# A change to a kernel

A Trainium2 kernel in Tile for eight cores. Each change is traced through the code before it is run; then its result is given, and at the end why.

## The inputs

From the reference program:

~~~python
D_MODEL = 2048
BATCH = 1
SEQ = 256
DEPTH = 1
CHUNK = 64
LEFT_CHUNKS = 8
BAND = (LEFT_CHUNKS + 1) * CHUNK
MEM_LEN = 256
A_HEADS = 16
A_HEAD_DIM = 64
A_WIDTH = A_HEADS * A_HEAD_DIM
MAX_REL = 128
B_HEADS = 16
QK_NOPE = 128
QK_ROPE = 64
V_HEAD = 128
Q_LORA = 512
KV_LORA = 512
ROPE_THETA = 10000.0
B_WIDTH = B_HEADS * V_HEAD
Q_BLOCK = 128
X_HEADS = 4
X_HEAD_DIM = D_MODEL // X_HEADS
D_FF = 5504
N_BRANCH = 2
IN_SPLITS = (A_WIDTH, 2 * A_WIDTH, 3 * A_WIDTH, 3 * A_WIDTH + Q_LORA,
             3 * A_WIDTH + Q_LORA + KV_LORA + QK_ROPE)
IN_COLS = 3 * A_WIDTH + Q_LORA + KV_LORA + QK_ROPE + N_BRANCH * D_MODEL
ALPHA = (2.0 * DEPTH) ** 0.25
BETA = (8.0 * DEPTH) ** -0.25
LN_EPS = 1e-5
RMS_EPS = 1e-6
NEG_INF = -1e30
kernel_name = 'hybrid_chunked_mla_macaron_deepnorm'
~~~

The reference program's inputs, by name, type and shape, before any split over the cores:

~~~text
x: bfloat16 [1, 256, 2048]
mem: bfloat16 [1, 256, 2048]
ffn1_w_in: bfloat16 [1, 2048, 11008]
ffn1_w_out: bfloat16 [1, 5504, 2048]
ln_ffn1_g: bfloat16 [1, 2048]
ln_ffn1_b: bfloat16 [1, 2048]
w_in: bfloat16 [1, 2048, 8256]
gate_bias: bfloat16 [1, 4096]
rel_bias: bfloat16 [1, 16, 257]
q_a_norm: bfloat16 [1, 512]
w_q_b: bfloat16 [1, 512, 3072]
kv_a_norm: bfloat16 [1, 512]
w_kv_b: bfloat16 [1, 512, 4096]
w_o_a: bfloat16 [1, 1024, 2048]
w_o_b: bfloat16 [1, 2048, 2048]
w_out: bfloat16 [1, 2048, 2048]
ln_mix_g: bfloat16 [1, 2048]
ln_mix_b: bfloat16 [1, 2048]
mem_ln_g: bfloat16 [1, 2048]
mem_ln_b: bfloat16 [1, 2048]
w_xq: bfloat16 [1, 2048, 2048]
w_xkv: bfloat16 [1, 2048, 4096]
w_xo: bfloat16 [1, 2048, 2048]
ln_x_g: bfloat16 [1, 2048]
ln_x_b: bfloat16 [1, 2048]
ffn2_w_in: bfloat16 [1, 2048, 11008]
ffn2_w_out: bfloat16 [1, 5504, 2048]
ln_ffn2_g: bfloat16 [1, 2048]
ln_ffn2_b: bfloat16 [1, 2048]
~~~

## The kernel

This version passes the check below. Parts that the changes do not touch are left out, as marked.

~~~python
import numpy as np
import concourse.bass as bass
from concourse import mybir
BF = mybir.dt.bfloat16
F32 = mybir.dt.float32
F16 = mybir.dt.float16
I32 = mybir.dt.int32
ACT = mybir.ActivationFunctionType
ALU = mybir.AluOpType
AX = mybir.AxisListType
GROUPS = [list(range(8))]
ALL = ("core_a", "core_b", "hbm")
PAIRS = ("core_a", "core_b")
ALPHA = float(2.0 ** 0.25)
NEG = -1e30
D = 2048
def input_shard_spec():
    return {
        "ffn1_w_out": (None, ALL, None),
        "ffn2_w_out": (None, ALL, None),
        "rel_bias": (None, ALL, None),
        "w_q_b": (None, None, ALL),
# ... lines 23 to 30 left out
def _tables():
    inv = 1.0 / (10000.0 ** (np.arange(0, 64, 2, dtype=np.float32) / 64))
    ang = np.arange(256, dtype=np.float32)[:, None] * inv[None, :]
    cos, sin = np.cos(ang), np.sin(ang)
    rope = np.concatenate([cos, cos, -sin, sin], axis=1).astype(np.float32)
    p = np.arange(128)
    ident = np.eye(128, dtype=np.float32)
    flip = ident[::-1].copy()
    blk = (p[:, None] % 16 == p[None, :] % 16).astype(np.float32) / D
    return rope, np.concatenate([ident, flip, blk], axis=1)
def kernel(tc, ins, outs):
    nc = tc.nc
    out = outs[0]
    pe, act, dve, pool_e, sp = nc.tensor, nc.scalar, nc.vector, nc.gpsimd, nc.sync
    pid = sp.partition_id()
    rope_np, const_np = _tables()
    rope_d = nc.inline_tensor(rope_np, name="rope_tab")
    const_d = nc.inline_tensor(const_np, name="const_tab")
    window = []
    done = {}
    now = [0.0]
    dclk = [1.0]
    def arrive(key):
        done[key] = dclk[0] + 2.0
    def ld(dst, src):
        inst = sp.dma_start(out=dst, in_=src)
        w = 6 if len(window) < 24 else 2
        if len(window) >= w:
            tc.add_manual_dep(
                inst.ins,
                window[-w].ins.name,
                mybir.DependencyInfo(mybir.DependencyClass.Sync, mybir.DependencyReason.DATA),
                reason="load window",
            )
        window.append(inst)
        run_bytes = 2 * dst.shape[-1]
        slow = 1.0 if run_bytes >= 512 else 1.34 if run_bytes >= 256 else 1.8
        dclk[0] = max(dclk[0], now[0]) + float(np.prod(dst.shape)) * 2 / 330e3 * slow
        return inst
    with (
        tc.sbuf_pool(name="big", bufs=1) as wp,
        tc.sbuf_pool(name="rx", bufs=1) as rx,
        tc.sbuf_pool(name="cst", bufs=1) as cp,
        tc.sbuf_pool(name="tmp", bufs=2) as tp,
        tc.sbuf_pool(name="tmp1", bufs=1) as t1p,
        tc.psum_pool(name="acc", bufs=6) as pacc,
        tc.psum_pool(name="tps", bufs=2) as ptp,
        tc.tile_pool(name="dr", bufs=1, space=bass.MemoryType.DRAM) as drp,
    ):
        rs_rx = [rx.tile([128, 8, 258], F16, name=f"rs_rx{h}") for h in range(2)]
        h_all = [rx.tile([128, 8, 16, 16], F16, name=f"h_all{h}") for h in range(2)]
        lat_all = rs_rx
        o_all = [rx.tile([128, 8, 384], F16, name=f"o_all{h}") for h in range(2)]
        m_all = rx.tile([128, 8, 512], F16, name="m_all")
        f_rx = [m_all[:, :, bass.ts(h, 256)] for h in range(2)]
        h_lo = [o_all[h][:, :, 0:256] for h in range(2)]
        shared = [t[:] for t in (*rs_rx, *h_all, *o_all, m_all)]
        const_f = cp.tile([128, 384], F32, name="const_f")
        act.dma_start(out=const_f[:], in_=const_d[:, :])
        ident = cp.tile([128, 128], BF, name="ident")
        flip = cp.tile([128, 128], BF, name="flip")
        dve.tensor_copy(ident[:], const_f[:, 0:128])
        identh = cp.tile([128, 128], F16, name="identh")
# ... lines 94 to 97 left out
        xh = wp.tile([128, 2, D], BF, name="xh", tag="s8a")
        w1 = ins["ffn1_w_in"][0].rearrange("(k p) n -> p k n", p=128)
        w2 = ins["ffn2_w_in"][0].rearrange("(k p) n -> p k n", p=128)
        def ffn_in_tile(name, c, w, step=4):
            t = wp.tile([128, 4, 1392], BF, name=f"{name}{c}", tag=f"fi{c}")
            for kk in range(0, 4, step):
                ts = slice(kk, kk + step)
                ks = slice(4 * c + kk, 4 * c + kk + step)
                ld(t[:, ts, 0:704], w[:, ks, bass.ds(pid * 688, 704)])
                ld(t[:, ts, 704:752], w[:, ks, bass.ds(pid * 688 + 6144, 48)])
                ld(t[:, ts, 752:1392], w[:, ks, bass.ds(pid * 688 + 5504, 640)])
            return t
        def small(dst, src):
            dclk[0] += 0.25
            sp.dma_start(out=dst, in_=src)
        own_x = cp.tile([128, 2, 256], BF, name="own_x")
        own_m = cp.tile([128, 2, 256], BF, name="own_m")
        ln_gb = {}
        def load_gb(nm):
            t = cp.tile([128, 2, 256], BF, name=f"gb_{nm}")
            for i, c in enumerate(("g", "b")):
                v = ins[f"{nm}_{c}"][0]
                small(t[:, i, :], bass.AP(v.tensor, v.offset, [[256, 8], [0, 16], [1, 256]]))
            ln_gb[nm] = t
            pool_e.tensor_scalar(t[:, 0, :], t[:, 0, :], 0.0625, None, ALU.mult)
        gain_d = drp.tile([1024], BF, name="gain_d")
        lgb = cp.tile([128, 1], BF, name="lgb")
        lg = cp.tile([128, 1], F32, name="lg")
        gbias = cp.tile([128, 4], BF, name="gbias")
        gbh = cp.tile([128, 4], F32, name="gbh")
        ext = drp.tile([2, 384], BF, name="ext")
        rel = ins["rel_bias"][0]
        rel_s = cp.tile([2, 384], BF, name="rel_s")
        rel_f = cp.tile([2, 1], F32, name="rel_f")
        hank = cp.tile([128, 2, 2, 128], BF, name="hank")
        rope_t = cp.tile([128, 2, 128], F32, name="rope_t")
        def small0():
            for g in range(2):
                small(own_m[:, g, :], ins["mem"][0][bass.ts(g, 16), :].rearrange("t (c f) -> c t f", c=8))
            load_gb("mem_ln")
            arrive("small")
        def small1():
            small(rel_s[:, 0:257], rel[:, :])
            small(gain_d[0:512], ins["q_a_norm"][0])
            small(gain_d[512:1024], ins["kv_a_norm"][0])
            for i in range(2):
                small(
                    gbias[:, 2 * i : 2 * i + 2],
                    ins["gate_bias"][0][bass.ds(pid * 256 + 2048 * i, 256)].rearrange("(m p) -> p m", p=128),
                )
        def small2():
            for h in range(2):
                small(
                    own_x[:, h, :],
                    x[bass.ds(pid * 16 + 128 * h, 16), :].rearrange("t (c f) -> c t f", c=8),
                )
            small(lgb[:], gain_d[bass.ds(pid * 128, 128)].rearrange("(p o) -> p o", o=1))
            load_gb("ln_ffn1")
            dve.tensor_copy(lg[:], lgb[:])
            dve.tensor_scalar(gbh[:], gbias[:], 0.5, None, ALU.mult)
            dve.tensor_copy(rel_f[:], rel_s[:, 256:257])
            dve.tensor_scalar(rel_s[:, 257:384], rel_s[:, 129:256], 0.0, rel_f[:, 0:1], ALU.mult, ALU.add)
        def small3():
            small(ext[:], rel_s[:])
            load_gb("ln_mix")
        def small4():
            small(rope_t[:], rope_d[:, :].rearrange("(h p) f -> p h f", p=128))
            load_gb("ln_x")
            for hd in range(2):
                for far in range(2):
                    e = ext[hd : hd + 1, 0:128]
                    small(hank[:, hd, far, :], bass.AP(e.tensor, e.offset + 1 + 128 * far, [[1, 128], [1, 128]]))
            load_gb("ln_ffn2")
        w1i = []
        for c in range(4):
            for h in range(2):
                ld(xh[:, h, bass.ts(c, 512)], x[bass.ts(h, 128), bass.ts(c, 512)])
            w1i.append(ffn_in_tile("f1i", c, w1, 4 if c else 2))
            arrive(f"w1i{c}")
            (small0, small1, small2, small3)[c]()
        def up_slice(m):
            return slice(752 + 128 * m, 880 + 128 * m)
        fo_rem = cp.tile([128, D], BF, name="fo_rem")
        pool_e.memset(fo_rem[:], 0.0)
        def ffn_out_tiles(name):
            w = ins[name][0]
            tiles = []
            for k in range(5):
                t = wp.tile([128, D], BF, name=f"{name}{k}", tag=f"fo{k}")
                ld(t[:], w[bass.ts(k, 128), :])
                tiles.append(t)
            ld(fo_rem[0:48, :], w[640:688, :])
            return tiles + [fo_rem]
        w1o = ffn_out_tiles("ffn1_w_out")
        arrive("w1o")
        small4()
        xkv = ins["w_xkv"][0].rearrange("(k p) n -> p k n", p=128)
        wk = wp.tile([128, 16, 512], BF, name="wk", tag="s16")
        for q in range(4):
            ld(wk[:, bass.ts(q, 4), :], xkv[:, bass.ts(q, 4), bass.ds((pid // 2) * 512, 512)])
        arrive("wk")
        maskh = cp.tile([128, 128], BF, name="maskh")
        pool_e.memset(maskh[:], 0.0)
        pool_e.memset(maskh[0:64, 0:64], NEG)
        ones = cp.tile([128, 1], F32, name="ones")
        pool_e.memset(ones[:], 1.0)
        kaz, qaT, vaz, kpz, zg = [], [], [], [], []
        for h in range(2):
            t = cp.tile([128, 2, 128], F16, name=f"kaz{h}")
            pool_e.memset(t[:], 0.0)
            kaz.append(t)
            t = cp.tile([128, 2, 128], F16, name=f"vaz{h}")
            pool_e.memset(t[:], 0.0)
            vaz.append(t)
            qaT.append(cp.tile([128, 128], F16, name=f"qaT{h}"))
            kpz.append(cp.tile([128, 2, 128], F16, name=f"kpz{h}"))
            zg.append(cp.tile([128, 4, 128], F16, name=f"zg{h}"))
        def newton_rsqrt16(v, n, tag):
            y = tp.tile([128, n], F32, name="nw_y", tag=f"nw_y{tag}")
            dve.tensor_scalar(y[:].bitcast(I32), v.bitcast(I32), -0.5, 1597463007.0, ALU.mult, ALU.add)
            for off in (-3.0, -12.0):
                a = tp.tile([128, n], F32, name="nw_a", tag=f"nw_a{tag}")
                if n == 1:
                    dve.scalar_tensor_tensor(a[:], y[:], v, y[:], ALU.mult, ALU.mult)
                else:
                    dve.tensor_tensor(a[:], y[:], y[:], ALU.mult)
                    dve.tensor_tensor(a[:], a[:], v, ALU.mult)
                y2 = tp.tile([128, n], F32, name="nw_y", tag=f"nw_y{tag}")
# ... lines 226 to 228 left out
        def ln_core(tag, t, st, gb, dst, lo=None):
            junk = t1p.tile([128, 256], BF, name="ln_junk")
            act.activation(junk[:], t, ACT.Square, accum_out=st[:, 1:2])
            yield 0, 2.4, 0
            ps = ptp.tile([128, 2], F32, name="ln_ps", tag="tp")
            pe.matmul(ps[:], blk, st[:], start=True, stop=True)
            mv = t1p.tile([128, 2], F32, name="ln_mv", tag=f"ln_mv{tag}")
            dve.tensor_copy(mv[:], ps[:])
            nv = t1p.tile([128, 1], F32, name="ln_nv", tag=f"ln_nv{tag}")
            dve.scalar_tensor_tensor(nv[:], mv[:, 0:1], mv[:, 0:1], mv[:, 1:2], ALU.mult, ALU.subtract)
            v = t1p.tile([128, 1], F32, name="ln_v", tag=f"ln_v{tag}")
            dve.tensor_scalar(v[:], nv[:], -1.0, 1e-5, ALU.mult, ALU.add)
            u = t1p.tile([128, 256], F32, name="ln_u", tag=f"ln_u{tag}")
            dve.scalar_tensor_tensor(u[:], t, mv[:, 0:1], gb[:, 0, :], ALU.subtract, ALU.mult)
            yield 0.1, 1.2, 0
            y = newton_rsqrt16(v[:], 1, tag)
            yield 0, 0.9, 0
            if lo is None:
                dve.scalar_tensor_tensor(dst, u[:], y[:], gb[:, 1, :], ALU.mult, ALU.add)
            else:
                dve.scalar_tensor_tensor(u[:], u[:], y[:], gb[:, 1, :], ALU.mult, ALU.add)
                dve.tensor_copy(dst, u[:])
                dve.tensor_tensor(lo, u[:], dst, ALU.subtract)
            yield 0, 0.6 if lo is None else 1.2, 0
            return u
        def transpose_rows(dst, src):
            ps = ptp.tile([128, 2, 128], F16, name="tr_ps", tag="tp")
            for s in range(2):
                pe.transpose(ps[:, s, :], src[:, bass.ts(s, 128)], identh[:])
            for s in range(2):
                dve.tensor_copy(
                    dst.rearrange("f t (c s) -> f s c t", s=2)[:, s],
                    ps[:, s, :].rearrange("f (c t) -> f c t", t=16),
                )
# ... lines 263 to 266 left out
        ):
            sems = list(cc.sems)
            def gather(dst, src, pat="R p f -> S p R f"):
                sem = sems.pop()
                inc = cc.remote_dma_broadcast_einops(dst, src, remote_sem=sem, repeat=pat)
                cc.wait_inc(sem, inc, acquire=[dst])
                return sent(np.prod(src.shape) / 32768)
            def scatter(dst, src):
                sem = sems.pop()
                inc = cc.remote_dma_broadcast_einops(
                    dst, src, remote_sem=sem,
                    rearrange="R (S p) (c f) -> S (c p) R f", sizes=dict(p=16, c=8),
                )
                cc.wait_inc(sem, inc, acquire=[dst])
                return sent(1.0)
            def sent(size):
                wait = min(max(dclk[0] - now[0], 0.0), 3.0)
                dclk[0] = max(dclk[0], now[0]) + 1.46 * size
                return 1.2 + wait + 1.46 * size
            tasks = []
            def spawn(gen, rank=1):
                tasks.append([rank, now[0], gen, None])
            def run():
                while tasks:
                    live = []
                    for i, (rank, ready, _, need) in enumerate(tasks):
                        if need is not None:
                            if need not in done:
                                continue
                            ready = max(ready, done[need])
                        live.append((max(ready, now[0]), rank, i))
                    assert live, [t[3] for t in tasks]
                    when, _, i = min(live)
                    now[0] = when
                    task = tasks[i]
                    try:
# ... lines 303 to 306 left out
                    if isinstance(got, str):
                        task[3] = got
                    else:
                        now[0] += got[0]
                        task[0], task[1], task[3] = got[2], now[0] + got[1], None
            def hlo(hf, k):
                return h_lo[hf].rearrange("p r (t k) -> p r t k", k=16)[:, :, :, k]
            def hk(hf, k):
                return h_all[hf][:].rearrange("p r t k -> p (r t) k")[:, :, k]
            KO = (5, 0, 1, 2, 3, 4)
            resid = [cp.tile([128, 256], F32, name=f"resid{h}") for h in range(2)]
            def swiglu(dst, g_ps, u_ps, rows, n):
                th = tp.tile([128, n], F16, name="sw_th", tag="sw_th")
                act.activation(th[0:rows, :], g_ps, ACT.Tanh, scale=0.5)
                s = tp.tile([128, n], F32, name="sw_s", tag="sw_s")
                dve.scalar_tensor_tensor(s[0:rows, :], th[0:rows, :], 1.0, g_ps, ALU.add, ALU.mult)
                dve.tensor_tensor(dst, s[0:rows, :], u_ps, ALU.mult)
            aT = cp.tile([128, 6, 256], F16, name="aT")
            pool_e.memset(aT[:, 5, :], 0.0)
            def row_out(hf, lhs, wts, rank):
                part = tp.tile([128, D], F16, name="part")
                n = len(lhs)
                for c in range(4):
                    ps = pacc.tile([128, 512], F32, name="ro_ps", tag="acc")
                    for k in range(n):
                        pe.matmul(ps[:], lhs[k], wts[k][:, bass.ts(c, 512)], start=(k == 0), stop=(k == n - 1))
                    act.copy(part[:, bass.ts(c, 512)], ps[:])
                    yield n * 0.263, 0, rank
                yield 0, scatter(rs_rx[hf][:, :, 0:256], part[:]), 0
            def ln_stage(hf, scale, gb, last=False, split=False):
                rs = rs_rx[hf][:, :, 0:256]
                s1 = t1p.tile([128, 4, 256], F16, name="s1")
                dve.tensor_tensor(s1[:], rs[:, 0:4, :], rs[:, 4:8, :], ALU.add)
                s2 = t1p.tile([128, 2, 256], F16, name="s2")
                dve.tensor_tensor(s2[:], s1[:, 0:2, :], s1[:, 2:4, :], ALU.add)
                s3 = t1p.tile([128, 256], F16, name="s3")
                dve.tensor_tensor(s3[:], s2[:, 0, :], s2[:, 1, :], ALU.add)
                t = t1p.tile([128, 256], F32, name="ln_t", tag=f"ln_t{hf}")
                st = tp.tile([128, 2], F32, name="ln_st")
                dve.scalar_tensor_tensor(t[:], s3[:], scale, resid[hf][:], ALU.mult, ALU.add, accum_out=st[:, 0:1])
                hb = t1p.tile([128, 256], BF if last else F16, name="ln_hb", tag=f"ln_hb{hf}")
                lo = tp.tile([128, 256], F16, name="ln_lo") if split else None
                xn = yield from ln_core(hf, t[:], st, gb, hb[:], lo[:] if split else None)
                if last:
                    gather(f_rx[hf], hb[:].bitcast(F16))
                    return
                hT = tp.tile([128, 16, 16], F16, name="ln_hT")
                transpose_rows(hT[:], hb[:])
                lat = gather(h_all[hf][:].rearrange("p r t k -> p r (t k)"), hT[:].rearrange("p t k -> p (t k)"))
                r = resid[hf]
                if split:
                    lT = tp.tile([128, 16, 16], F16, name="ln_lT")
                    transpose_rows(lT[:], lo[:])
                    gather(h_lo[hf], lT[:].rearrange("p t k -> p (t k)"))
                    act.activation(r[:], xn[:], ACT.Copy, scale=ALPHA)
                else:
                    act.activation(r[:], hb[:], ACT.Copy, scale=ALPHA)
                yield 0.2, lat + 0.2, 1 + hf
            mT = cp.tile([128, 2, 16, 16], F16, name="mT")
            kxT = cp.tile([128, 4, 256], F16, name="kxT")
            vx = cp.tile([128, 2, 256], F16, name="vx")
            m_v = m_all[:].rearrange("p r (t k) -> p (r t) k", k=16)
            def mem_norm():
                yield "small"
                for g in range(2):
                    t = t1p.tile([128, 256], F32, name="ln_t", tag="ln_t0")
                    st = tp.tile([128, 2], F32, name="ln_st")
                    act.activation(t[:], own_m[:, g, :], ACT.Copy, accum_out=st[:, 0:1])
                    hb = t1p.tile([128, 256], F16, name="ln_hb", tag="ln_hb0")
                    yield from ln_core(0, t[:], st, ln_gb["mem_ln"], hb[:])
                    transpose_rows(mT[:, g], hb[:])
                lat = gather(m_all[:], mT[:].rearrange("p g t k -> p (g t k)"))
                for h in range(2):
                    act.activation(resid[h][:], own_x[:, h, :], ACT.Copy, scale=ALPHA)
                yield 0, lat, 3.5
                done["mem"] = now[0]
            def mem_kv():
                yield "mem"
                yield "wk"
                for m in range(4):
                    ps = pacc.tile([128, 256], F32, name="kx_ps", tag="acc")
                    for k in range(16):
                        pe.matmul(ps[:], wk[:, k, bass.ts(m, 128)], m_v[:, :, k], start=(k == 0), stop=(k == 15))
                        if k % 4 == 3:
                            yield 0.53, 0, 1.5
                    act.copy(kxT[:, m, :], ps[:])
                done["kx"] = now[0]
                yield "wv"
                for g in range(2):
                    ps = pacc.tile([128, 256], F32, name="vx_ps", tag="acc")
                    for k in range(16):
                        pe.matmul(ps[:], m_v[:, bass.ts(g, 128), k], W["wv"][:, k, :], start=(k == 0), stop=(k == 15))
                        if k % 4 == 3:
                            yield 0.53, 0, 1.5
                    act.copy(vx[:, g, :], ps[:])
                done["vx"] = now[0]
            xT = wp.tile([128, 16, 256], BF, name="xT", tag="s8b")
            wi = ins["w_in"][0].rearrange("(k p) n -> p k n", p=128)
            W = {}
            def ffn1():
                accs = [pacc.tile([128, 2, 256], F32, name=f"f1_{m}", tag="acc") for m in range(6)]
                def turn(c):
                    ps = ptp.tile([128, 4, 256], BF, name="xt_ps", tag="tp")
                    for kk in range(4):
                        for h in range(2):
                            pe.transpose(ps[:, kk, bass.ts(h, 128)], xh[:, h, bass.ts(4 * c + kk, 128)], ident[:])
                    act.copy(xT[:, 4 * c : 4 * c + 2, :], ps[:, 0:2])
                    dve.tensor_copy(xT[:, 4 * c + 2 : 4 * c + 4, :], ps[:, 2:4])
                turn(0)
                for c in range(4):
                    w = w1i[c]
                    yield f"w1i{c}"
                    def mm(kk, m):
                        k = 4 * c + kk
                        st, sp_ = (k == 0), (k == 15)
                        if m < 5:
                            pe.matmul(accs[m][:, 0, :], w[:, kk, bass.ts(m, 128)], xT[:, k, :], start=st, stop=sp_, skip_group_check=True)
                            pe.matmul(accs[m][:, 1, :], w[:, kk, up_slice(m)], xT[:, k, :], start=False, stop=sp_, skip_group_check=True)
                        else:
                            pe.matmul(accs[m][0:112, 0, :], w[:, kk, 640:752], xT[:, k, :], start=st, stop=sp_)
                    if c < 3:
                        for kk in range(4):
# ... lines 429 to 431 left out
                            if kk == 2:
                                turn(c + 1)
                        if c == 2:
                            load_wv()
                            load_vlk()
                            load_qk()
                    else:
                        for m in (5, 0, 1, 2, 3, 4):
                            for kk in range(4):
                                mm(kk, m)
                            if m < 5:
                                swiglu(aT[:, m, :], accs[m][:, 0, :], accs[m][:, 1, :], 128, 256)
                            else:
                                swiglu(aT[0:48, 5, :], accs[5][0:48, 0, :], accs[5][64:112, 0, :], 48, 256)
                            yield 1.05, 0, 1
                done["f1in"] = now[0]
                load_gate(0)
                load_gate(1)
                spawn(half(0), 1)
                spawn(half(1), 2)
            def load_wv():
                W["wv"] = wv = wp.tile([128, 16, 256], BF, name="wv", tag="s8a")
                for q in range(2):
                    ld(wv[:, bass.ts(q, 8), :], xkv[:, bass.ts(q, 8), bass.ds(pid * 256 + 2048, 256)])
                arrive("wv")
            def load_vlk():
                W["vlk"] = w_vlk = wp.tile([128, 16, 320], BF, name="w_vlk", tag="fi0")
                for q in range(2):
                    ks = bass.ts(q, 8)
                    ld(w_vlk[:, ks, 0:128], wi[:, ks, bass.ds(pid * 128 + 3072, 128)])
                arrive("lat")
                for q in range(2):
                    ks = bass.ts(q, 8)
                    ld(w_vlk[:, ks, 128:192], wi[:, ks, 4096:4160])
                    ld(w_vlk[:, ks, 192:320], wi[:, ks, bass.ds(pid * 128 + 2048, 128)])
                arrive("vlk")
            def load_qk():
                W["qk"] = w_qk = wp.tile([128, 16, 256], BF, name="w_qk", tag="fi1")
                for i in range(2):
                    for q in range(2):
                        ks = bass.ts(q, 8)
                        ld(w_qk[:, ks, bass.ts(i, 128)], wi[:, ks, bass.ds(pid * 128 + 1024 * i, 128)])
                arrive("qk")
            def load_gate(i):
                t = wp.tile([128, 16, 256], BF, name=f"wg{i}", tag=f"fi{2 + i}")
                for q in range(2):
                    ks = bass.ts(q, 8)
                    ld(t[:, ks, :], wi[:, ks, bass.ds(pid * 256 + 4160 + 2048 * i, 256)])
                W.setdefault("wg", []).append(t)
                arrive(f"wg{i}")
            def load_rest():
                yield "row1_1"
                W["wkvb"] = wkvb = wp.tile([128, 4, 512], BF, name="wkvb", tag="fo1")
                ld(wkvb[:], ins["w_kv_b"][0].rearrange("(k p) n -> p k n", p=128))
                W["wqb"] = wqb = wp.tile([128, 4, 384], BF, name="wqb", tag="fo2")
                ld(wqb[:], ins["w_q_b"][0].rearrange("(k p) n -> p k n", p=128))
                arrive("wb")
                W["woa"] = woa = wp.tile([128, 8, 256], BF, name="woa", tag="fo0")
                ld(woa[:], ins["w_o_a"][0].rearrange("(k p) n -> p k n", p=128))
                W["wob"] = []
                for q in range(2):
                    t = wp.tile([128, 8, 256], BF, name=f"wob{q}", tag=f"fo{3 + q}")
                    W["wob"].append(t)
                    ld(t[:], ins["w_o_b"][0].rearrange("(k p) n -> p k n", p=128)[:, bass.ts(q, 8), :])
                W["wout"] = wout = wp.tile([128, 2, D], BF, name="wout", tag="s8b")
                for q in range(2):
                    ld(wout[:, q, :], ins["w_out"][0].rearrange("(k p) n -> p k n", p=128)[:, q, :])
                arrive("wo")
                yield "kx"
                W["wxq"] = wxq = wp.tile([128, 16, 512], BF, name="wxq", tag="s16")
                for q in range(4):
                    ld(wxq[:, bass.ts(q, 4), :], ins["w_xq"][0].rearrange("(k p) n -> p k n", p=128)[:, bass.ts(q, 4), :])
                arrive("wxq")
                yield "vx"
                W["wxo"] = wxo = wp.tile([128, 2, D], BF, name="wxo", tag="s8a")
                for q in range(2):
                    ld(wxo[:, q, :], ins["w_xo"][0].rearrange("(k p) n -> p k n", p=128)[:, q, :])
                arrive("wxo")
                W["w2i"] = []
                for c, key in enumerate(("vlk1", "qk1", "g1", "g1")):
                    yield key
                    W["w2i"].append(ffn_in_tile("f2i", c, w2))
                    arrive(f"w2i{c}")
                yield "y1"
                W["w2o"] = ffn_out_tiles("ffn2_w_out")
                arrive("w2o")
            def rope(dst, src, hf, heads):
                tab = rope_t[:, hf, :]
                t1 = t1p.tile([128, heads, 64], F32, name="rp1")
                t2 = t1p.tile([128, heads, 64], F32, name="rp2")
                for i in range(heads):
                    s = src[:, bass.ts(i, 64)]
                    dve.tensor_tensor(t1[:, i, :], s, tab[:, 0:64], ALU.mult)
                    dve.tensor_tensor(t2[:, i, 0:32], s[:, 32:64], tab[:, 64:96], ALU.mult)
                    dve.tensor_tensor(t2[:, i, 32:64], s[:, 0:32], tab[:, 96:128], ALU.mult)
                dve.tensor_tensor(dst, t1[:].rearrange("p a b -> p (a b)"), t2[:].rearrange("p a b -> p (a b)"), ALU.add)
            def mixer_proj(hf):
                yield "lat"
                w_vlk = W["vlk"]
                lps = pacc.tile([128, 128], F32, name="lat_ps", tag="acc")
                for k in range(16):
                    pe.matmul(lps[:], w_vlk[:, k, 0:128], hk(hf, k), start=(k == 0), stop=False)
                yield 1.06, 0.4, 1 + 0.1 * hf
                for k in range(16):
                    pe.matmul(lps[:], w_vlk[:, k, 0:128], hlo(hf, k), start=False, stop=(k == 15))
                yield 1.06, 0, 1 + 0.1 * hf
                lat = tp.tile([128, 258], F16, name="lat")
                sq = t1p.tile([128, 128], F32, name="sq")
                act.activation(sq[:], lps[:], ACT.Square)
                dve.tensor_scalar(lat[:, 0:128], lps[:], lg[:], None, ALU.mult)
                dve.scalar_tensor_tensor(lat[:, 128:256], lps[:], lg[:], lat[:, 0:128], ALU.mult, ALU.subtract)
                spawn(proj_rest(hf), 1 + 0.1 * hf)
                yield 0, 0.6, 0
                sps = ptp.tile([128, 1], F32, name="ss_ps", tag="tp")
                pe.matmul(sps[:], sq[:], ones[:], start=True, stop=True)
                dve.tensor_copy(lat[:, 256:257].bitcast(BF), sps[:])
                dve.tensor_tensor(lat[:, 257:258].bitcast(BF), sps[:], lat[:, 256:257].bitcast(BF), ALU.subtract)
                yield 0.3, gather(lat_all[hf][:], lat[:]), 0
            def proj_rest(hf):
# ... lines 551 to 553 left out
                ps = pacc.tile([128, 2, 128], F32, name="qk_ps", tag="acc")
# ... lines 555 to 562 left out
                ps = pacc.tile([128, 192], F32, name="vlk_ps", tag="acc")
# ... lines 564 to 571 left out
                kp = tp.tile([128, 3, 64], F16, name="kp")
# ... lines 573 to 578 left out
                kps = ptp.tile([128, 2, 128], F16, name="kp_ps", tag="tp")
# ... lines 580 to 584 left out
            def gates(hf):
                yield "wg0"
                yield "wg1"
                ps = pacc.tile([128, 4, 128], F32, name="g_ps", tag="acc")
# ... lines 589 to 597 left out
            oT = [tp.tile([128, 3, 128], F16, name="oT") for _ in range(2)]
            knT, vB = [None, None], [None, None]
            def softmax(s_ps, n, scale, tag):
                mx = t1p.tile([128, 1], F32, name="sm_mx", tag=f"sm_mx{tag}")
                dve.tensor_reduce(mx[:], s_ps, AX.X, ALU.max, negate=True)
                if scale is not None:
                    m2 = t1p.tile([128, 1], F32, name="sm_m2", tag=f"sm_m2{tag}")
                    dve.tensor_tensor(m2[:], mx[:], scale, ALU.mult)
                    mx = m2
                p = t1p.tile([128, n], F16, name="sm_p", tag=f"smp{tag}")
                sm = t1p.tile([128, 1], F32, name="sm_s", tag=f"sm_s{tag}")
                act.activation(p[:], s_ps, ACT.Exp, bias=mx[:], scale=1.0 if scale is None else scale, accum_out=sm[:])
                yield 0, 1.1, 0
                rs = t1p.tile([128, 1], F32, name="sm_r", tag=f"sm_r{tag}")
# ... lines 612 to 615 left out
            def transpose_p(p, nb, tag):
                pT = t1p.tile([128, nb, 128], F16, name="pT", tag=f"pT{tag}")
                ps = ptp.tile([128, nb, 128], F16, name="pT_ps", tag="tp")
                for b in range(nb):
                    pe.transpose(ps[:, b, :], p[:, bass.ts(b, 128)], identh[:])
                dve.tensor_copy(pT[:], ps[:])
                yield 0.07 * nb, 0.5, 0
                return pT
            def a_head(hf, i, res):
                nb = hf + 1
                ps = pacc.tile([128, 128 * nb], F32, name="sa_ps", tag="acc")
# ... lines 627 to 636 left out
            def att_a(hf):
# ... lines 638 to 646 left out
                ps = pacc.tile([128, 128], F32, name="oa_ps", tag="acc")
# ... lines 648 to 653 left out
            def mla_proj(hf):
# ... lines 655 to 657 left out
                v = t1p.tile([128, 2], F32, name="rms_v", tag=f"rms_v{hf}")
# ... lines 659 to 663 left out
                qs = t1p.tile([128, 1], F32, name="rms_qs", tag=f"rms_qs{hf}")
                dve.tensor_scalar(qs[:], y[:, 0:1], float(192 ** -0.5), None, ALU.mult)
                ps = pacc.tile([128, 512], F32, name="kv_ps", tag="acc")
# ... lines 667 to 673 left out
                kn = tp.tile([128, 2, 2, 128], F16, name="kn", tag="kq")
                dve.tensor_scalar(kn[:, 0], psv[:, :, 0, :], y[:, 1:2], None, ALU.mult)
                dve.scalar_tensor_tensor(kn[:, 1], psv[:, :, 0, :], y[:, 1:2], kn[:, 0], ALU.mult, ALU.subtract)
                vb = cp.tile([128, 2, 128], F16, name=f"vb{hf}")
                act.activation(vb[:], psv[:, :, 1, :], ACT.Copy, scale=y[:, 1:2])
                vB[hf] = vb
                qps = pacc.tile([128, 2, 128], F32, name="qn_ps", tag="acc")
# ... lines 681 to 687 left out
                pps = pacc.tile([128, 2, 64], F32, name="qp_ps", tag="acc")
# ... lines 689 to 695 left out
                qn = tp.tile([128, 2, 2, 128], F16, name="qn", tag="kq")
                act.copy(qn[:, 0], qps[:])
                kps = ptp.tile([128, 2, 2, 128], F16, name="kn_ps", tag="tp")
# ... lines 699 to 701 left out
                kt = cp.tile([128, 2, 2, 128], F16, name=f"knT{hf}")
                act.copy(kt[:], kps[:])
                knT[hf] = kt
                qp = tp.tile([128, 128], F16, name="qp")
# ... lines 706 to 708 left out
                qps2 = ptp.tile([128, 128], F16, name="qpT_ps", tag="tp")
                pe.transpose(qps2[:], qp[:], identh[:])
                qpT = tp.tile([128, 128], F16, name="qpT")
# ... lines 712 to 715 left out
            def b_head(hf, i, qs, qn, qpT):
                nb = hf + 1
                ps = pacc.tile([128, 128 * nb], F32, name="sb_ps", tag="acc")
# ... lines 719 to 728 left out
                ops = pacc.tile([128, 128], F32, name="ob_ps", tag="acc")
# ... lines 730 to 734 left out
            def mixer_out(hf):
                yield "wo"
                woa, wob, wout = W["woa"], W["wob"], W["wout"]
                zT = tp.tile([128, 2, 128], F16, name="zT")
                za = t1p.tile([128, 2, 128], F32, name="za")
                for m in range(2):
                    ps = pacc.tile([128, 2, 128], F32, name="y_ps", tag="acc")
# ... lines 742 to 758 left out
            def cross(hf):
                wxq, wxo = W["wxq"], W["wxo"]
                ps = pacc.tile([128, 4, 128], F32, name="xq_ps", tag="acc")
                for m in range(4):
                    for k in range(16):
                        pe.matmul(ps[:, m], wxq[:, k, bass.ts(m, 128)], hk(hf, k), start=(k == 0), stop=(k == 15))
                    yield 1.06, 0, 2 + 0.1 * hf
                qx = tp.tile([128, 4, 128], F16, name="qx", tag="kq")
                act.activation(qx[:, 0:2], ps[:, 0:2], ACT.Copy, scale=xscale)
                dve.tensor_scalar(qx[:, 2:4], ps[:, 2:4], xscale, None, ALU.mult)
                yield 0, 0.5, 0
                ps = pacc.tile([128, 256], F32, name="sx_ps", tag="acc")
                for m in range(4):
                    pe.matmul(ps[:], qx[:, m, :], kxT[:, m, :], start=(m == 0), stop=(m == 3))
                yield 0.53, 0.1, 0
                p = yield from softmax(ps[:], 256, None, f"x{hf}")
                pT = yield from transpose_p(p, 2, f"x{hf}")
                ops = pacc.tile([128, 2, 128], F32, name="ox_ps", tag="acc")
                for m in range(2):
                    for b in range(2):
                        pe.matmul(ops[:, m, :], vx[:, b, bass.ts(m, 128)], pT[:, b, :], start=(b == 0), stop=(b == 1))
                ox = tp.tile([128, 2, 128], F16, name="ox")
                act.copy(ox[:, 0], ops[:, 0])
                dve.tensor_copy(ox[:, 1], ops[:, 1])
                yield 0.27, 0.4, 0
                yield from row_out(hf, [ox[:, k, :] for k in range(2)], [wxo[:, k, :] for k in range(2)], 2 + 0.1 * hf)
            def ffn2(hf):
                hs = bass.ts(hf, 128)
                yield "w2i3"
                w2i = W["w2i"]
                for m in (5, 0, 1, 2, 3, 4):
                    ps = pacc.tile([128, 2, 128], F32, name="f2_ps", tag="acc")
                    for k in range(16):
                        w, kk = w2i[k // 4], k % 4
                        st, sp_ = (k == 0), (k == 15)
                        if m < 5:
                            pe.matmul(ps[:, 0], w[:, kk, bass.ts(m, 128)], hk(hf, k), start=st, stop=sp_)
                        else:
                            pe.matmul(ps[0:112, 0], w[:, kk, 640:752], hk(hf, k), start=st, stop=sp_)
                    yield 1.06, 0, 3 + 0.1 * hf
                    if m < 5:
                        for k in range(16):
                            pe.matmul(ps[:, 1], w2i[k // 4][:, k % 4, up_slice(m)], hk(hf, k), start=(k == 0), stop=(k == 15))
                        yield 1.06, 0, 3 + 0.1 * hf
                        swiglu(aT[:, m, hs], ps[:, 0, :], ps[:, 1, :], 128, 128)
                    else:
                        swiglu(aT[0:48, 5, hs], ps[0:48, 0, :], ps[64:112, 0, :], 48, 128)
                yield 0, 0.9, 3 + 0.1 * hf
                yield "w2o"
                yield from row_out(hf, [aT[:, k, hs] for k in KO], [W["w2o"][k] for k in KO], 3 + 0.1 * hf)
            def half(hf):
                hs = bass.ts(hf, 128)
                yield "w1o"
                yield from row_out(hf, [aT[:, k, hs] for k in KO], [w1o[k] for k in KO], 1 + 0.1 * hf)
                done[f"row1_{hf}"] = now[0]
                yield from ln_stage(hf, 0.25, ln_gb["ln_ffn1"], split=True)
                yield from mixer_proj(hf)
                qs, qn, qpT = yield from mla_proj(hf)
                yield f"kp{hf}"
                if hf:
                    yield "bh00"
                    yield "bh01"
                for i in range(2):
                    spawn(b_head(hf, i, qs, qn, qpT), 0)
                yield f"oa{hf}"
                yield f"bh{hf}0"
                yield f"bh{hf}1"
                yield 0, gather(o_all[hf][:], oT[hf][:].rearrange("p a b -> p (a b)")), 1 + hf
                yield from mixer_out(hf)
                yield from ln_stage(hf, 0.5, ln_gb["ln_mix"])
                yield "wxq"
                yield "wxo"
                yield from cross(hf)
                yield from ln_stage(hf, 1.0, ln_gb["ln_x"])
                yield from ffn2(hf)
                yield from ln_stage(hf, 0.25, ln_gb["ln_ffn2"], last=True)
                for q in range(2):
                    eng = act if q and hf else sp
                    for c in range(4 * q, 4 * q + 4):
                        eng.dma_start(
                            out=out[0, hs, bass.ts(c, 256)].rearrange("(r p) f -> p r f", p=16).bitcast(F16),
                            in_=f_rx[hf][16 * c : 16 * c + 16, :, :],
                        )
# ... lines 842 to 847 left out
~~~

## The check

Each version is built for the chip and then run in the instruction-level simulator with its race detector on. The run must end, and the outputs must be finite and agree with the reference within bounds. A version can fail by a data race, a semaphore race, a deadlock, NaN or inf, wrong values, a read of memory that it has not written, or a refusal by the build. The simulator fills memory that was never written with NaN and refuses most reads of bytes that still belong to an earlier tile. Tile gives a tile its slot at its first write; tiles of one tag take their slots in the order in which the code first writes them, while other ready work may be reordered; a deadlock over slots is found when the kernel is built.

## Change 1, to the kernel above

~~~diff
--- before.py
+++ after.py
@@ -54,18 +54,22 @@
         done[key] = dclk[0] + 2.0
     def ld(dst, src):
         inst = sp.dma_start(out=dst, in_=src)
-        w = 6 if len(window) < 24 else 2
-        if len(window) >= w:
-            tc.add_manual_dep(
-                inst.ins,
-                window[-w].ins.name,
-                mybir.DependencyInfo(mybir.DependencyClass.Sync, mybir.DependencyReason.DATA),
-                reason="load window",
-            )
-        window.append(inst)
+        size = float(np.prod(dst.shape)) * 2
+        limit, total = (3.2e6 if len(window) < 24 else 1.15e6), size
+        for earlier, amount in reversed(window):
+            total += amount
+            if total > limit:
+                tc.add_manual_dep(
+                    inst.ins,
+                    earlier.ins.name,
+                    mybir.DependencyInfo(mybir.DependencyClass.Sync, mybir.DependencyReason.DATA),
+                    reason="load window",
+                )
+                break
+        window.append((inst, size))
         run_bytes = 2 * dst.shape[-1]
-        slow = 1.0 if run_bytes >= 512 else 1.34 if run_bytes >= 256 else 1.8
-        dclk[0] = max(dclk[0], now[0]) + float(np.prod(dst.shape)) * 2 / 330e3 * slow
+        slow = 1.0 if run_bytes >= 512 else 1.83
+        dclk[0] = max(dclk[0], now[0]) + size / 330e3 * slow
         return inst
     with (
         tc.sbuf_pool(name="big", bufs=1) as wp,
@@ -182,20 +186,16 @@
         def ffn_out_tiles(name):
             w = ins[name][0]
             tiles = []
+            ld(fo_rem[0:48, :], w[640:688, :])
             for k in range(5):
                 t = wp.tile([128, D], BF, name=f"{name}{k}", tag=f"fo{k}")
                 ld(t[:], w[bass.ts(k, 128), :])
                 tiles.append(t)
-            ld(fo_rem[0:48, :], w[640:688, :])
             return tiles + [fo_rem]
         w1o = ffn_out_tiles("ffn1_w_out")
         arrive("w1o")
         small4()
         xkv = ins["w_xkv"][0].rearrange("(k p) n -> p k n", p=128)
-        wk = wp.tile([128, 16, 512], BF, name="wk", tag="s16")
-        for q in range(4):
-            ld(wk[:, bass.ts(q, 4), :], xkv[:, bass.ts(q, 4), bass.ds((pid // 2) * 512, 512)])
-        arrive("wk")
         maskh = cp.tile([128, 128], BF, name="maskh")
         pool_e.memset(maskh[:], 0.0)
         pool_e.memset(maskh[0:64, 0:64], NEG)
@@ -314,6 +314,7 @@
             def hk(hf, k):
                 return h_all[hf][:].rearrange("p r t k -> p (r t) k")[:, :, k]
             KO = (5, 0, 1, 2, 3, 4)
+            KF = (*range(8, 16), *range(8))
             resid = [cp.tile([128, 256], F32, name=f"resid{h}") for h in range(2)]
             def swiglu(dst, g_ps, u_ps, rows, n):
                 th = tp.tile([128, n], F16, name="sw_th", tag="sw_th")
@@ -333,6 +334,20 @@
                     act.copy(part[:, bass.ts(c, 512)], ps[:])
                     yield n * 0.263, 0, rank
                 yield 0, scatter(rs_rx[hf][:, :, 0:256], part[:]), 0
+            def row_out_early(hf, lhs, wts):
+                part = tp.tile([128, D], F16, name="part")
+                pss = [pacc.tile([128, 512], F32, name="ro_ps", tag="acc") for _ in range(4)]
+                n = len(lhs)
+                for k in range(n):
+                    for c in range(4):
+                        pe.matmul(pss[c][:], lhs[k], wts[k][:, bass.ts(c, 512)], start=(k == 0), stop=(k == n - 1))
+                    yield 1.05, 0, 0.9
+                for c in range(4):
+                    if c % 2:
+                        dve.tensor_copy(part[:, bass.ts(c, 512)], pss[c][:])
+                    else:
+                        act.copy(part[:, bass.ts(c, 512)], pss[c][:])
+                yield 0, scatter(rs_rx[hf][:, :, 0:256], part[:]) + 0.6, 0
             def ln_stage(hf, scale, gb, last=False, split=False):
                 rs = rs_rx[hf][:, :, 0:256]
                 s1 = t1p.tile([128, 4, 256], F16, name="s1")
@@ -375,22 +390,14 @@
                     hb = t1p.tile([128, 256], F16, name="ln_hb", tag="ln_hb0")
                     yield from ln_core(0, t[:], st, ln_gb["mem_ln"], hb[:])
                     transpose_rows(mT[:, g], hb[:])
-                lat = gather(m_all[:], mT[:].rearrange("p g t k -> p (g t k)"))
                 for h in range(2):
                     act.activation(resid[h][:], own_x[:, h, :], ACT.Copy, scale=ALPHA)
+                yield "row1_1"
+                lat = gather(m_all[:], mT[:].rearrange("p g t k -> p (g t k)"))
                 yield 0, lat, 3.5
                 done["mem"] = now[0]
             def mem_kv():
                 yield "mem"
-                yield "wk"
-                for m in range(4):
-                    ps = pacc.tile([128, 256], F32, name="kx_ps", tag="acc")
-                    for k in range(16):
-                        pe.matmul(ps[:], wk[:, k, bass.ts(m, 128)], m_v[:, :, k], start=(k == 0), stop=(k == 15))
-                        if k % 4 == 3:
-                            yield 0.53, 0, 1.5
-                    act.copy(kxT[:, m, :], ps[:])
-                done["kx"] = now[0]
                 yield "wv"
                 for g in range(2):
                     ps = pacc.tile([128, 256], F32, name="vx_ps", tag="acc")
@@ -400,6 +407,15 @@
                             yield 0.53, 0, 1.5
                     act.copy(vx[:, g, :], ps[:])
                 done["vx"] = now[0]
+                yield "wk"
+                for m in range(4):
+                    ps = pacc.tile([128, 256], F32, name="kx_ps", tag="acc")
+                    for k in range(16):
+                        pe.matmul(ps[:], W["wk"][k // 8][:, k % 8, bass.ts(m, 128)], m_v[:, :, k], start=(k == 0), stop=(k == 15))
+                        if k % 4 == 3:
+                            yield 0.53, 0, 1.5
+                    act.copy(kxT[:, m, :], ps[:])
+                done["kx"] = now[0]
             xT = wp.tile([128, 16, 256], BF, name="xT", tag="s8b")
             wi = ins["w_in"][0].rearrange("(k p) n -> p k n", p=128)
             W = {}
@@ -432,7 +448,6 @@
                             if kk == 2:
                                 turn(c + 1)
                         if c == 2:
-                            load_wv()
                             load_vlk()
                             load_qk()
                     else:
@@ -445,8 +460,6 @@
                                 swiglu(aT[0:48, 5, :], accs[5][0:48, 0, :], accs[5][64:112, 0, :], 48, 256)
                             yield 1.05, 0, 1
                 done["f1in"] = now[0]
-                load_gate(0)
-                load_gate(1)
                 spawn(half(0), 1)
                 spawn(half(1), 2)
             def load_wv():
@@ -486,6 +499,8 @@
                 W["wqb"] = wqb = wp.tile([128, 4, 384], BF, name="wqb", tag="fo2")
                 ld(wqb[:], ins["w_q_b"][0].rearrange("(k p) n -> p k n", p=128))
                 arrive("wb")
+                load_gate(0)
+                load_gate(1)
                 W["woa"] = woa = wp.tile([128, 8, 256], BF, name="woa", tag="fo0")
                 ld(woa[:], ins["w_o_a"][0].rearrange("(k p) n -> p k n", p=128))
                 W["wob"] = []
@@ -493,11 +508,20 @@
                     t = wp.tile([128, 8, 256], BF, name=f"wob{q}", tag=f"fo{3 + q}")
                     W["wob"].append(t)
                     ld(t[:], ins["w_o_b"][0].rearrange("(k p) n -> p k n", p=128)[:, bass.ts(q, 8), :])
+                load_wv()
                 W["wout"] = wout = wp.tile([128, 2, D], BF, name="wout", tag="s8b")
                 for q in range(2):
                     ld(wout[:, q, :], ins["w_out"][0].rearrange("(k p) n -> p k n", p=128)[:, q, :])
                 arrive("wo")
-                yield "kx"
+                W["wk"] = []
+                for h, key in enumerate(("vlk1", "qk1")):
+                    yield key
+                    t = wp.tile([128, 8, 512], BF, name=f"wk{h}", tag=f"fi{h}")
+                    for q in range(2):
+                        ks = slice(8 * h + 4 * q, 8 * h + 4 * q + 4)
+                        ld(t[:, bass.ts(q, 4), :], xkv[:, ks, bass.ds((pid // 2) * 512, 512)])
+                    W["wk"].append(t)
+                arrive("wk")
                 W["wxq"] = wxq = wp.tile([128, 16, 512], BF, name="wxq", tag="s16")
                 for q in range(4):
                     ld(wxq[:, bass.ts(q, 4), :], ins["w_xq"][0].rearrange("(k p) n -> p k n", p=128)[:, bass.ts(q, 4), :])
@@ -507,10 +531,10 @@
                 for q in range(2):
                     ld(wxo[:, q, :], ins["w_xo"][0].rearrange("(k p) n -> p k n", p=128)[:, q, :])
                 arrive("wxo")
-                W["w2i"] = []
-                for c, key in enumerate(("vlk1", "qk1", "g1", "g1")):
+                W["w2i"] = [None] * 4
+                for c, key in ((2, "g1"), (3, "g1"), (0, "kx"), (1, "kx")):
                     yield key
-                    W["w2i"].append(ffn_in_tile("f2i", c, w2))
+                    W["w2i"][c] = ffn_in_tile("f2i", c, w2, 2)
                     arrive(f"w2i{c}")
                 yield "y1"
                 W["w2o"] = ffn_out_tiles("ffn2_w_out")
@@ -784,21 +808,21 @@
                 yield from row_out(hf, [ox[:, k, :] for k in range(2)], [wxo[:, k, :] for k in range(2)], 2 + 0.1 * hf)
             def ffn2(hf):
                 hs = bass.ts(hf, 128)
-                yield "w2i3"
+                yield "w2i1"
                 w2i = W["w2i"]
                 for m in (5, 0, 1, 2, 3, 4):
                     ps = pacc.tile([128, 2, 128], F32, name="f2_ps", tag="acc")
-                    for k in range(16):
+                    for k in KF:
                         w, kk = w2i[k // 4], k % 4
-                        st, sp_ = (k == 0), (k == 15)
+                        st, sp_ = (k == KF[0]), (k == KF[-1])
                         if m < 5:
                             pe.matmul(ps[:, 0], w[:, kk, bass.ts(m, 128)], hk(hf, k), start=st, stop=sp_)
                         else:
                             pe.matmul(ps[0:112, 0], w[:, kk, 640:752], hk(hf, k), start=st, stop=sp_)
                     yield 1.06, 0, 3 + 0.1 * hf
                     if m < 5:
-                        for k in range(16):
-                            pe.matmul(ps[:, 1], w2i[k // 4][:, k % 4, up_slice(m)], hk(hf, k), start=(k == 0), stop=(k == 15))
+                        for k in KF:
+                            pe.matmul(ps[:, 1], w2i[k // 4][:, k % 4, up_slice(m)], hk(hf, k), start=(k == KF[0]), stop=(k == KF[-1]))
                         yield 1.06, 0, 3 + 0.1 * hf
                         swiglu(aT[:, m, hs], ps[:, 0, :], ps[:, 1, :], 128, 128)
                     else:
@@ -808,8 +832,10 @@
                 yield from row_out(hf, [aT[:, k, hs] for k in KO], [W["w2o"][k] for k in KO], 3 + 0.1 * hf)
             def half(hf):
                 hs = bass.ts(hf, 128)
-                yield "w1o"
-                yield from row_out(hf, [aT[:, k, hs] for k in KO], [w1o[k] for k in KO], 1 + 0.1 * hf)
+                if hf == 0:
+                    yield from row_out_early(hf, [aT[:, k, hs] for k in KO], [w1o[k] for k in KO])
+                else:
+                    yield from row_out(hf, [aT[:, k, hs] for k in KO], [w1o[k] for k in KO], 1.1)
                 done[f"row1_{hf}"] = now[0]
                 yield from ln_stage(hf, 0.25, ln_gb["ln_ffn1"], split=True)
                 yield from mixer_proj(hf)
@@ -828,6 +854,7 @@
                 yield from ln_stage(hf, 0.5, ln_gb["ln_mix"])
                 yield "wxq"
                 yield "wxo"
+                yield "kx"
                 yield from cross(hf)
                 yield from ln_stage(hf, 1.0, ln_gb["ln_x"])
                 yield from ffn2(hf)
~~~

### Trace

1. Diff, hunk by hunk.
 - `ld`: the load window is counted in bytes (3.2e6, later 1.15e6), entries are `(inst, size)`, and the clock factor becomes 1.83.
 - `ffn_out_tiles`: the `fo_rem` load goes first.
 - `wk` under tag `s16` is removed from the start.
 - `KF` is added.
 - `row_out_early` is added: four `acc` tiles open together, one `part`.
 - `mem_norm`: a wait on `row1_1` is put before the gather into `m_all`.
 - `mem_kv`: vx comes before kx; `W["wk"][k // 8][:, k % 8, ...]`.
 - `ffn1`: `load_wv` and both `load_gate` calls leave.
 - `load_rest`: gates, wv, `wk0`/`wk1` (tags `fi0`, `fi1`) enter; w2i is loaded in order 2, 3, 0, 1 with step 2.
 - `ffn2`: waits `w2i1`, loops in `KF` order.
 - `half`: drops `w1o`, uses the early form for half 0, adds a wait on `kx`.

2. Window. For the first load `reversed(window)` is empty, so no dependency is made and `(inst, size)` is appended. Loads of 128*4*704*2 = 720,896 bytes, 49,152 and 655,360 add to 1.43e6 for a full chunk; once the sum passes the limit, one Sync edge goes to a load earlier in the code, then `break`. Could an edge point forward? `earlier` always comes from entries already appended, so these edges form no cycle among themselves. Buffer safety does not rest on these edges: slots and data are tracked per tile.

3. `fo_rem`. `pool_e.memset(fo_rem[:], 0.0)` precedes the load of rows 0:48, and rows 48:128 stay zero. The second load, after "y1", overwrites rows that the two ffn1 row-outs read; those matmuls were traced before `row1_1`, and `load_rest` is past that key. Closed.

4. `row_out_early`. Each `ro_ps` is [128,512] F32 = 2048 bytes, one bank; the pool has 6. At k=0 the four matmuls open four banks with no yield between. Do the six ffn1 accumulators block them? All swiglu reads of `accs` are traced before `spawn(half(0), 1)`, so slots free independently. k=0 uses `aT[:, 5, hs]` with `fo_rem`, a middle trip (k=3) uses `aT[:, 2]` with `w1o[2]`, and k=5 uses `aT[:, 4]` with `w1o[4]` and stop. Each start clears bits in its own bank only, as the Trainium skill states for PSUM, so interleaving the four groups is sound.

 The copies read separate PSUM tiles and write F16 in SBUF, legal for ScalarE and VectorE. They fill columns 0:2048 of `part` before the scatter reads it.

5. Does dropping the wait on "w1o" expose unwritten weights? `w1o = ffn_out_tiles("ffn1_w_out")` is traced before any task runs, and the matmuls depend on those DMAs by tile. The key moved only the trace order.

 Could `row1_1` be marked while half 0 still needs `fo0`..`fo4`? The early form returns with rank 0.9 and zero delay; half 1 starts at rank 2. Half 0 therefore traces all six trips first.

6. Tag orders.
 - `fi0`: f1i0, w_vlk, wk0, f2i0.
 - `fi1`: f1i1, w_qk, wk1, f2i1.
 - `fi2`: f1i2, wg0, f2i2; `fi3`: f1i3, wg1, f2i3.
 - `s8a`: xh, wv, wxo. `s8b`: xT, wout. `s16`: wxq alone.

 wk0 is 8*512*2 = 8192 bytes per partition against 4*1392*2 = 11,136 for the tag, so it fits. It is written after `vlk1`, `qk1`; the lines setting these in `proj_rest` are left out, but the old code guarded f2i0 and f2i1 in the same tags with these keys. They come earlier in time now; `mixer_proj(1)` issues its own `w_vlk` reads before spawning `proj_rest(1)`, and a straggling read of half 0 would only delay the release, since nothing printed makes it depend on wk0. f2i0 and f2i1 wait "kx", after the last wk matmul is traced. wxo waits "vx", the last wv read. wv follows xh, whose last transpose is in `turn(3)`.

7. wk indices. Tile h gets source blocks `8*h + 4*q` to +4 in local `ts(q, 4)`: h=0 covers 0–7, h=1 covers 8–15. Reads: k=0 uses tile 0 row 0, k=7 tile 0 row 7, k=8 tile 1 row 0, k=15 tile 1 row 7. All 16 are written, and the list is complete before `arrive("wk")`.

8. Circular keys? `load_rest` waits row1_1, vlk1, qk1, vx, g1, kx, y1. row1_1 needs only ffn1 and row-outs. vx needs mem (row1_1) and wv, issued before the vlk1 wait. wg0 and wg1 arrive before it too, so gates can reach g1. kx needs wk, issued before the vx wait. y1 needs wo and half 0's bh keys, none of which needs wxq. Half 0 stops at wxq, wxo, kx, each produced without it by then. `w2i1` is last of the four, so no `None` in `W["w2i"]` is read. Gates, att_a and mixer_out bodies are partly left out and not judged.

9. Later `mem_kv` now competes for `acc` with mixer tiles. Could six holders wait on a seventh? kx_ps and vx_ps end in a `act.copy` to kxT or vx in the cst pool, and their matmuls need wk, wv and m_all only. The releases behind wk come from w_vlk and w_qk matmuls whose accumulators are first written earlier. No cycle in the printed lines.

10. resid. `ln_stage` reads `resid[hf]`, written by `mem_norm` from own_x. That write now stands before `yield "row1_1"`, and `mem_norm` starts at "small", after the first chunk, with roughly 10 µs of delays, well before ffn1's end plus a row-out and scatter. Its `ln_t0` and `ln_hb0` uses likewise finish before half 0's stage. Had the write stayed after the gather, ln_stage(0) could have preceded it; it does not.

11. m_all across cores. Final gathers write `f_rx`, a view of m_all, while `m_v` reads move later. A remote core's last gather needs its ln_ffn2, which needs this core's ffn2 scatter, hence this core's cross, which reads all of kxT and vx. Those copies follow the last m_v matmul. Since half 0 needs all 256 memory columns, f_rx[0] is covered too. Gather and scatter counts are unchanged, so `sems.pop()` does not run out, and order is equal on all cores.

12. `KF` = 8..15, 0..7. Start at k=8 (w2i[2], kk=0), middle k=15 then 0, stop at k=7 (w2i[1], kk=3). The second group's start clears bits of a finished group; the data of `ps[:, 0]` remain, as the Trainium skill says only bits are cleared. ffn_in_tile with step 2 covers kk 0–1 and 2–3 for all column ranges.

13. `cross` reads kxT after "kx" and vx after "wxo", which follows "vx". Every new read has its writer earlier in the code.

14. Weighing: no fault found. The riskiest access is the wk pair in `fi0`/`fi1`, closed by `for h, key in enumerate(("vlk1", "qk1"))` before it and the "kx" keys after it; the second is the late m_all read, closed by kxT's dependence. The residue is unseen `proj_rest` and scheduler behaviour. The forecast is a pass.

Verdict before the run: it passes the check (chance of passing: 85 in 100).

### Result

The version passed the check.

## Why change 1 passed

A near version read memory that it had not written, or went out of bounds:

~~~text
concourse.bass_interp.WorkerFailure: Worker process crashed during simulation: 1 (exit code 1), 2 (exit code 1), 3 (exit code 1), 5 (exit code 1), 6 (exit code 1), 7 (exit code 1), 8 (exit code 1)
Worker 1 raised RuntimeError: Attempt to read data for sbuf tensor resid0_251 (id: 55) accessed memory that's uninitialized
(The other workers' errors are in this exception's `raised`, and on stderr.)
~~~

From that version to this one:

~~~diff
--- before.py
+++ after.py
@@ -391,8 +391,8 @@
                     yield from ln_core(0, t[:], st, ln_gb["mem_ln"], hb[:])
                     transpose_rows(mT[:, g], hb[:])
+                for h in range(2):
+                    act.activation(resid[h][:], own_x[:, h, :], ACT.Copy, scale=ALPHA)
                 yield "row1_1"
                 lat = gather(m_all[:], mT[:].rearrange("p g t k -> p (g t k)"))
-                for h in range(2):
-                    act.activation(resid[h][:], own_x[:, h, :], ACT.Copy, scale=ALPHA)
                 yield 0, lat, 3.5
                 done["mem"] = now[0]
~~~

The easiest break was the residual. `ln_stage` reads `resid[hf]` in `dve.scalar_tensor_tensor(t[:], s3[:], scale, resid[hf][:], ...)`, and for half 0 the first writer is `mem_norm`. The change adds `yield "row1_1"` there. In this version the `act.activation(resid[h][:], own_x[:, h, :], ...)` loop stands above that yield, so both residuals are traced soon after the memory norm.

In the near version the loop stood below it. `row1_1` is set only after half 1's row-out. Half 1 spends four turns of 6 * 0.263, about 6.3, and then its scatter wait of at least 2.66, roughly 9 in all. Half 0's scatter wait is between 3.26 and 6.26 from the same point, so `ln_stage(0)` is traced before the copy exists. The message agrees: a read of `resid0_251` that is uninitialized. It names the tensor, not the reading instruction; the `ln_stage` read is likely.

The deciding rule comes from the code: generators are traced in the order `run` picks them, and a read traced before its writer has no earlier writer to depend on. The near version's behaviour on a chip is not run.

The weight and memory moves hold by the keys `vlk1`, `qk1`, `kx` and by the `vx` wait before wxo.

The trace in hindsight. Step 10 decided it: it named the residual write above `yield "row1_1"` and what a later place would allow, which the near run bears out. Its "roughly 10 µs" recounts to 10.4 for two passes of 5.2. The closing ranking put the wk pair first, while the neighbouring failure was at `resid`. Steps 6, 8 and 9 rested partly on `proj_rest`, `gates` and `mixer_out`, whose key-setting lines are left out, and step 10 on the unprinted spawn of `mem_norm`. The pass settles these doubts for the simulated build; it settles nothing about a chip.

To carry over. When a new wait is put inside a generator task, check each write below it for a reader in another task that can be traced before that write, and keep such writes above the wait or make the reader wait on a key that is set after the write, as `yield "kx"` does before `cross`.
